# A change to a kernel

A Trainium2 kernel in raw Bass. Each change is traced through the code before it is run; then its result is given, and at the end why.

## The inputs

From the reference program:

~~~python
D_MODEL = 1024
BATCH = 1
SEQ = 1024
DEPTH = 1
HEAD_DIM = 64
Q_BLOCK = 128
CONV_WIDTH = 3
CONV_CH = 256
DSA_HEADS = 4
IDX_HEADS = 4
IDX_DIM = 64
DSA_TOPK_MAX = 256
FOX_HEADS = 4
SWA_HEADS = 4
SWA_KV_HEADS = 2
WINDOW = 128
N_BRANCH = 4
BRANCH_WIDTH = 256
D_FF = -(-8 * D_MODEL // (3 * 256)) * 256
RMS_EPS = 1e-6
N_MOD = 6
IN_SIZES = (
    CONV_CH, CONV_CH, CONV_CH,
    DSA_HEADS * HEAD_DIM, HEAD_DIM, HEAD_DIM,
    IDX_HEADS * IDX_DIM, IDX_DIM, IDX_HEADS,
    FOX_HEADS * HEAD_DIM, FOX_HEADS * HEAD_DIM, FOX_HEADS * HEAD_DIM, FOX_HEADS,
    SWA_HEADS * HEAD_DIM, SWA_KV_HEADS * HEAD_DIM, SWA_KV_HEADS * HEAD_DIM,
    N_BRANCH * D_MODEL,
)
IN_WIDTH = sum(IN_SIZES)
kernel_name = "hybrid_gated_parallel_mixers"
_drawn_inputs = setup_inputs
def setup_inputs(seed: int = 0) -> dict:
    key = jax.random.key(seed)
    ks = jax.random.split(key, 16)
    nrm = lambda k, shape, s: jax.random.normal(k, shape, jnp.float32) * s
    return {
        "x": nrm(ks[0], (BATCH, SEQ, D_MODEL), 1.0),
        "c": nrm(ks[1], (BATCH, D_MODEL), 1.0),
        "w_ada": nrm(ks[2], (DEPTH, D_MODEL, N_MOD * D_MODEL), 0.5 * D_MODEL ** -0.5),
        "b_ada": nrm(ks[3], (DEPTH, N_MOD * D_MODEL), 0.02),
        "norm_g": 1.0 + nrm(ks[4], (DEPTH, 4, D_MODEL), 0.05),
        "w_in": nrm(ks[5], (DEPTH, D_MODEL, IN_WIDTH), D_MODEL ** -0.5),
        "conv_w": nrm(ks[6], (DEPTH, CONV_WIDTH, CONV_CH), CONV_WIDTH ** -0.5),
        "fox_bias": 2.0 + nrm(ks[7], (DEPTH, FOX_HEADS), 0.5),
        "swa_sinks": nrm(ks[8], (DEPTH, SWA_HEADS), 0.5),
        "w_branch": nrm(ks[9], (DEPTH, N_BRANCH, BRANCH_WIDTH, D_MODEL), BRANCH_WIDTH ** -0.5),
        "w_o": nrm(ks[10], (DEPTH, D_MODEL, D_MODEL), D_MODEL ** -0.5),
        "w_gate": nrm(ks[11], (DEPTH, D_MODEL, D_FF), D_MODEL ** -0.5),
        "w_up": nrm(ks[12], (DEPTH, D_MODEL, D_FF), D_MODEL ** -0.5),
        "w_down": nrm(ks[13], (DEPTH, D_FF, D_MODEL), D_FF ** -0.5),
    }
def setup_inputs(seed=0):
    import zlib
    import numpy as np
    out = dict(_drawn_inputs(seed))
    spreads = {}
    factors = {'fox_bias': 2.905, 'swa_sinks': 8.0}
    for name, (base, spread) in spreads.items():
        noise = np.random.default_rng([zlib.crc32(name.encode()), seed]).standard_normal(out[name].shape)
        drawn = base * np.exp(spread * noise) if base else spread * noise
        out[name] = __import__('jax').numpy.asarray(drawn.astype(out[name].dtype))
    for name, factor in factors.items():
        out[name] = (out[name] * factor).astype(out[name].dtype)
    return out
~~~

## The kernel

This version passes the check below. Parts that the changes do not touch are left out, as marked.

~~~python
from contextlib import ExitStack, contextmanager
import concourse.bass as bass
from concourse import mybir
F32 = mybir.dt.float32
F32R = mybir.dt.float32r
BF16 = mybir.dt.bfloat16
ALU = mybir.AluOpType
ACT = mybir.ActivationFunctionType
P = 128
D = 1024
L = 1024
KT = D // P
TT = L // P
HALF = 512
HD = 64
HEADS = 4
BW = 256
BT = BW // P
# ... lines 19 to 21 left out
TOPK = min(256, L // 4)
KB0 = TOPK // P
WINDOW = 128
EPS = 1e-6
SCORE_ROUNDS, SWA_ROUNDS = 3, (5, 7)
BIG = 1e30
TAKEN = -3e38
# ... lines 29 to 36 stand in the diff
PIECES = (0, 3, 1, 5, 2, 4)
SLOTS = 6
OPERANDS, STEPS = 18, 14
STEP_BANK = (0, 1, 0, 1, 2, 3, 1)
STEP_NEW = (True, True, False, False, True, True, True)
# ... lines 42 to 48 left out
U_FOX, U_SWA, U_DSA = 0, HEADS * TT, HEADS * TT + TT
O_FOX, O_SWA, O_DSA = 0, 2 * TT, 3 * TT
MIX0 = 1
class Order:
    def __init__(self, eng, sem):
        self.eng, self.sem, self.base, self.k = eng, sem, 0, 0
# ... lines 55 to 63 left out
    def loop(self, n, per):
        start = self.base + self.k
        with self.eng.Fori(0, n) as i:
# ... lines 67 to 70 left out
def build(nc, x, w_z, w_v, w_gates, w_o, w_ffn, w_ada, cols, rows, per_head, consts, window_bias, distance, out):
    with ExitStack() as ctx:
        def sb(name, shape, dt=F32):
            return ctx.enter_context(nc.sbuf_tensor(name, shape, dt))
        def sem(name):
            return ctx.enter_context(nc.semaphore(name))
        h_t = sb("h_t", [P, 2, KT, L], F32R)
        w_t_at = nc.sbuf_base
        h_t_at = w_t_at - 2 * KT * L * 4
        w_t = sb("w_t", [P, 2, 2, GT], F32R)
        y_t_at = nc.sbuf_base
        y_t = sb("y_t", [P, 2, 2, BT, L], F32R)
        raw = sb("raw", [P, 2, GT])
        region_a_at = nc.sbuf_base
        region_a = sb("region_a", [P, 8 * L])
        region_b_at = nc.sbuf_base
        region_b = sb("region_b", [P, 8 * L])
        region_c_at = nc.sbuf_base
        region_c = sb("region_c", [P, 2 * L])
        region_d_at = nc.sbuf_base
        region_d = sb("region_d", [P, L])
# ... lines 92 to 110 left out
        stack_a = nc.alloc_sbuf_tensor_at("stack_a", [P, 4, L], F32R, offset=region_a_at)
        odd_lo = nc.alloc_sbuf_tensor_at("odd_lo", [P, L], F32R, offset=region_d_at)
        wide_a = nc.alloc_sbuf_tensor_at("wide_a", [P, 8, L], F32R, offset=region_a_at)
        wide_b = nc.alloc_sbuf_tensor_at("wide_b", [P, 4, 4, HALF], F32R, offset=region_b_at)
        slot_c = nc.alloc_sbuf_tensor_at("slot_c", [P, L], F32R, offset=region_c_at)
        h_f = nc.alloc_sbuf_tensor_at("h_f", [P, 2, KT, L], F32, offset=h_t_at)
        w_f = nc.alloc_sbuf_tensor_at("w_f", [P, 4 * GT], F32, offset=w_t_at)
        y_f = nc.alloc_sbuf_tensor_at("y_f", [P, 2, 2, BT, L], F32, offset=y_t_at)
        ya_back = nc.alloc_sbuf_tensor_at("ya_back", [P, BT, L], F32, offset=y_t_at + BT * L * 4)
        ps = ctx.enter_context(nc.psum_tensor("ps", [P, 8, HALF], F32))
        ya_dram = nc.dram_tensor("ya_dram", (P, BT, L), F32, kind="Internal").ap()
        key_dram = nc.dram_tensor("key_dram", (HD, 2, L), F32, kind="Internal").ap()
        mix_dram = nc.dram_tensor("mix_dram", (P, KT, L), F32, kind="Internal").ap()
        x1_dram = nc.dram_tensor("x1_dram", (P, TT, D), F32, kind="Internal").ap()
# ... lines 125 to 135 left out
        conv_z = region_a[:, 4 * L:4 * L + L + 2]
# ... lines 137 to 142 left out
        raw_v = region_b[:, TT * VN:TT * VN + KT * VN]
        ada_raw = [region_b[:, i * D:(i + 1) * D] for i in range(3)]
        ada_sum2 = region_b[:, TT * VN:TT * VN + 4 * D].rearrange("p (c n) -> p c n", c=4)
        x1 = region_b[:, :].rearrange("p (t n) -> p t n", t=8)
# ... lines 147 to 152 stand in the diff
        prj = region_d[:, HALF:L]
        act2 = [sig, prj]
        def y_hi(buf):
            return y_t[:, buf, 0]
        def y_lo(buf):
            return y_t[:, buf, 1]
        vw = y_t[:, :, :, :, :].rearrange("p a b c n -> p (a b c n)")
        vw_hi_flat, vw_lo_flat = vw[:, 0:KT * VN], vw[:, 4 * L:4 * L + KT * VN]
        vw_hi, vw_lo = (v.rearrange("p (k n) -> p k n", k=KT) for v in (vw_hi_flat, vw_lo_flat))
        vw_half = [slice(i * KT // 2 * VN, (i + 1) * KT // 2 * VN) for i in range(2)]
        ys = [vw[:, i * L:(i + 1) * L] for i in range(8)]
        lo_c, lo_d = [region_c[:, i * L:(i + 1) * L] for i in range(2)], region_d[:, :]
        stacks = {T_IDX: ("q", (ys[0], ys[1]), (lo_c[0], lo_c[0])),
                  T_IDX + 1: ("q", (ys[2], ys[3]), (lo_c[1], lo_c[1])),
                  T_IDX + 2: ("keys of two", (ys[4], ys[6]), (ys[5], ys[7])),
                  T_FOX: ("q", (stack_a[:, 0], stack_a[:, 1]), (lo_d, lo_d)),
# ... lines 169 to 181 stand in the diff
        slot_hi, slot_lo = [s[:, 0:HALF] for s in slot_of], [s[:, HALF:L] for s in slot_of]
        slot_f = [w_f[:, n * L + HALF:(n + 1) * L] for n in range(SLOTS - 1)] + [region_c[:, HALF:L]]
        raw_at = [raw[:, 0, 0:D], raw[:, 1, 0:D], region_d[:, :]]
        def h_block(kh, half):
# ... lines 186 to 191 left out
        t1, t1_f = b12, tuple(h_f[:, a, 0:4, HALF:L] for a in range(2))
# ... lines 193 to 204 left out
        def operand(n):
# ... lines 206 to 211 left out
            src = raw_at[b if s in (4, 5) else a]
            return src[:, HALF:L] if s in (2, 4, 6) else src[:, 0:HALF]
# ... lines 214 to 217 left out
        rows_of = [slice(0, HD), slice(HD, P)]
        def lo_halves(T):
            return 2 * sum(t < T for t in stack_order)
# ... lines 221 to 244 left out
        s_zf = sem("s_zf")
        s_z_lo = sem("s_z_lo")
        s_moved = {T: sem(f"s_moved{T}") for T in stacks }
        s_lo_odd = sem("s_lo_odd")
        s_lo_even = sem("s_lo_even")
        s_key_out = sem("s_key_out")
        s_key_in = sem("s_key_in")
# ... lines 252 to 276 left out
        s_table = sem("s_table")
        s_ys_hi = sem("s_ys_hi")
        s_ys = sem("s_ys")
        s_mix = sem("s_mix")
        s_row_sums = sem("s_row_sums")
# ... lines 282 to 287 stand in the diff
        s_oroot = sem("s_oroot")
        s_x1 = sem("s_x1")
        s_silu2 = sem("s_silu2")
# ... lines 291 to 318 left out
        fox_units = [("fox", b, 2 * pair + j) for pair in range(2) for b in reversed(range(TT)) for j in range(2)]
        swa_units = [("swa", b, None) for b in range(TT)]
        dsa_units = [("dsa", b, h) for b in reversed(range(TT)) for h in range(HEADS)]
        units = fox_units + swa_units + dsa_units
        def group_of(u):
            kind, b, h = units[u]
            if kind == "fox":
                return O_FOX + h // 2 * TT + TT - 1 - b, h % 2 == 0, h % 2 == 1
            if kind == "swa":
# ... lines 328 to 331 left out
        def group_turned(u, y):
            kind, b, h = units[u]
            src = group_bank(u)[:, BW:2 * BW].rearrange("p (c n) -> p c n", c=BT)
            q = slice(b * P, (b + 1) * P)
            if kind == "fox":
                return y[:, h // 2, q], src[:, 0]
            return y[:, :, q], src
# ... lines 339 to 343 left out
        def z_dest(T, half):
            c = slice(half * HALF, (half + 1) * HALF)
            if T < T_FOX:
                return z[:, (0, 1, 2, 3, 0, 2)[T - T_CONV], c], 1.0
            if T < T_AFS:
# ... lines 349 to 352 left out
        def stack_scale(T):
            return HD ** -0.5 if stacks[T][0] == "q" and T >= T_FOX else 1.0
        def stack_parts(T):
            _, hi, lo = stacks[T]
            return list(zip(rows_of, hi, lo))
        def score_units(n):
            every = [(b, h) for b in range(KB0, TT) for h in range(HEADS)]
            last = 2 * (T_FOX - T_CONV) - 5
# ... lines 361 to 367 stand in the diff
        afs = [("A", T_AFS), ("F", T_AFS + KT), ("S", T_AFS + 2 * KT)]
        block = ctx.enter_context(nc.Block())
        @block.sync
        def _(sp):
# ... lines 372 to 374 left out
            def ada_load(n, chunk, k):
                if n >= 3:
                    sp.wait_ge(s_ada_used, n - 2)
                src = w_ada[chunk, k] if k < KT else rows[chunk // 3:chunk // 3 + 1, :].partition_broadcast(P)
                sp.dma_start(ada_raw[n % 3], src).then_inc(s_ada[n % 3], 16)
            def tile_load(T, src, i=0, step=0):
                if T >= 2:
                    sp.wait_ge(s_w_lo, T - 1 + i * step)
                sp.dma_start(raw[:, T % 2, 0:src.shape[-1]], src).then_inc(s_raw[T % 2], 16)
# ... lines 384 to 394 left out
            for T in range(T_AFS):
                tile_load(T, w_z[T])
                if T == T_CONV + 2:
                    sp.wait_ge(s_z_lo, lo_halves(T_CONV))
                    for i, place in enumerate((stacks[T_IDX + 2][1][1], stacks[T_IDX + 2][2][1])):
                        sp.dma_start(key_dram[:, i, :], place[rows_of[1]].bitcast(F32)).then_inc(s_key_out, 16)
                if T == T_FOX:
# ... lines 402 to 404 left out
            for j in range(2):
                tile_load(T_AFS + j, w_gates[j])
            sp.wait_ge(s_logit, U_SWA)
            sp.dma_start(region_d[:, :], window_bias).then_inc(s_table, 16)
            sp.wait_ge(s_of, O_SWA)
# ... lines 410 to 427 stand in the diff
                sp.wait_ge(s, n)
                sp.dma_start(z[:, dt], mix_dram[:, dt, :]).then_inc(s_refill[dt >= 4], 16)
            for row in range(2):
                sp.dma_start(g_row[row], rows[2 + row:3 + row, :].partition_broadcast(P)).then_inc(s_rows, 16)
            for k in range(KT):
                for late in range(ADA_CUT[k], ADA_CUT[k + 1]):
                    ada_load(2 * KT + late, *ADA_LATE[late])
                T = T_GD + 2 + k
                tile_load(T, w_gates[3 * KT + T - T_GD] if T < T_WO else w_o[T - T_WO])
            for T in range(T_WO + 2, T_FFN):
                tile_load(T, w_o[T - T_WO])
# ... lines 439 to 442 left out
            for j, m in enumerate(FFN_FIRST):
# ... lines 444 to 447 left out
                tile_load(T_FFN + j, w_ffn[m])
# ... lines 449 to 469 left out
            with sp.Fori(1, FG - 1) as i:
# ... lines 471 to 481 left out
        def _(pe):
# ... lines 483 to 486 left out
            def tile_half(o, slot, half, k0=0, n=KT, m_hi=h_hi, m_lo=h_lo, read=None, between=None):
                for k in range(n):
# ... lines 489 to 492 left out
                    if read is not None:
                        mm.then_inc(read, 1)
                    if between is not None:
                        between(k)
# ... lines 497 to 538 left out
            def z_half(T, half):
# ... lines 540 to 542 left out
                if e >= 2:
                    pe.wait_ge(s_zf, e - 1)
                if T - 1 in stacks:
                    pe.wait_ge(s_z_lo, lo_halves(T - 1) + half + 1)
                tile_half(ps[:, half, :], T % 2, half).then_inc(s_z, 1)
            def z_group(T0, n):
                for T in range(T0, T0 + n):
                    z_half(T, 0)
                    z_half(T, 1)
            def wo_part(t, half, k):
                hi, lo = wo_at[k]
                tok, c = slice(t * P, (t + 1) * P), slice(half * HALF, (half + 1) * HALF)
                mm = product(ps[:, WO_BANK[t] + half, :], h_hi[:, k, tok], h_lo[:, k, tok], hi[:, c], lo[:, c],
# ... lines 556 to 572 left out
            z_group(T_IDX, T_CONV - T_IDX)
            for n in range(2 * (T_FOX - T_CONV)):
                z_half(T_CONV + n // 2, n % 2)
                for r, b, h in score_units(n):
                    if r == 0:
                        pe.wait_ge(s_z_lo, lo_halves(T_CONV))
                        for T in range(T_IDX, T_CONV):
                            pe.wait_ge(s_moved[T], 32)
# ... lines 581 to 598 left out
            def logits(u):
                kind, b, h = units[u]
# ... lines 601 to 604 left out
                if kind == "swa":
# ... lines 606 to 610 left out
                else:
                    if u == U_DSA + 2:
                        pe.wait_ge(s_moved[T_DSA + 1], 32)
                    if kind == "fox":
                        Tq, keys_of = T_FOX + h // 2, fox_keys[h // 2]
                    else:
                        Tq, keys_of = T_DSA + h // 2, dsa_keys
                    masked = kind == "fox" or b < KB0
# ... lines 619 to 623 left out
                            mm = pe.matmul(o[:, q], ident_b[:, :], tri_b[:, :], start=False, stop=True,
                                           skip_group_check=True)
                mm.then_inc(s_logit, 1)
            def turn(u):
# ... lines 628 to 633 stand in the diff
                blocks = [2 * hh + c for hh in range(HEADS) for c in ((0, 1) if b else (1,))] \
                    if kind == "swa" else range(b + 1)
                for c in blocks:
                    mm = pe.transpose(ps[:, c // 4, (c % 4) * P:(c % 4 + 1) * P],
                                      lg[u % 2][:, c * P:(c + 1) * P], ident)
                mm.then_inc(s_t, 1)
            def values(u):
                kind, b, h = units[u]
# ... lines 642 to 646 left out
                if kind == "swa":
                    cs = (0, 1) if b else (1,)
                    parts = [(hh, [(2 * hh + c, b - 1 + c, VS + hh // 2 * HD) for c in cs]) for hh in range(HEADS)]
                elif kind == "fox":
# ... lines 651 to 653 left out
                for col, terms in parts:
                    for n, (c, block_, v0) in enumerate(terms):
# ... lines 656 to 658 left out
            def turn_out(u):
                g, _, last = group_of(u)
# ... lines 661 to 663 left out
                for c in range(1 if units[u][0] == "fox" else BT):
# ... lines 665 to 667 left out
            def attention(u0, n, gate=None):
# ... lines 669 to 688 left out
                for _ in beside:
                    pass
            def gate_beside(T):
                if T is None:
                    for _ in range(5):
# ... lines 694 to 703 left out
            def gate_first(T, buf):
                for half in range(2):
                    tile_half(ps[:, 2 + half, :], T % 2, half, KT, BT, y_hi(buf), y_lo(buf)).then_inc(s_z, 1)
            z_group(T_FOX, 2)
            forget_sums(0)
            z_group(T_FOX + 2, 2)
            pe.wait_ge(s_forget, 2)
            pe.wait_ge(s_moved[T_FOX], 32)
            pe.wait_ge(s_moved[T_FOX + 2], 32)
# ... lines 713 to 716 left out
            z_group(T_SWA, 1)
            forget_sums(2)
            z_group(T_SWA + 1, 2)
            pe.wait_ge(s_forget, 4)
            pe.wait_ge(s_zf, 2 * T_AFS)
            pe.wait_ge(s_moved[T_FOX + 1], 32)
            pe.wait_ge(s_moved[T_FOX + 3], 32)
            pe.wait_ge(s_lo_odd, 64)
            pe.wait_ge(s_lo_even, 32)
            attention(U_FOX + 2 * TT, 2 * TT + TT, T_AFS)
            pe.wait_ge(s_pt, U_DSA)
            pe.wait_ge(s_of, O_DSA)
            def gate_tile(T, buf, i=0, read=None, between=None):
# ... lines 730 to 735 stand in the diff
            def gate_pairs(T0, buf, n=KT // 2):
                with pe.Fori(0, n) as i:
                    for j in range(2):
                        gate_tile(T0 + j, buf, i)
            pe.wait_ge(s_ya, 1)
            gate_first(T_AFS, 0)
            gate_tile(T_AFS + 1, 0)
# ... lines 743 to 759 stand in the diff
                                   start=True, stop=True)
                mm.then_inc(s_row_sums, 1)
            pe.wait_ge(s_ada_used, ADA_G1)
            row_sums(0)
            def column_sums(k):
                for c in range(2):
                    mm = pe.matmul(ps[:, 7, c * KT + k:c * KT + k + 1], ada_sum2[:, 1 + c, k * P:(k + 1) * P],
# ... lines 767 to 773 stand in the diff
                if k == 0:
                    pe.wait_ge(s_g_row, 1)
                    for half in range(2):
                        wo_part(2, half, k)
                    for half in range(2):
                        pe.wait_ge(s_zf, 2 * T_WO - 1 + half)
# ... lines 780 to 813 left out
            def first_half(j, half):
# ... lines 815 to 817 left out
                if j >= 2:
                    hi, lo = wide_a[:, 2 * (j - 2)], wide_a[:, 2 * (j - 2) + 1]
                else:
                    hi, lo = w_t[:, (T_FFN + j) % 2, 0], w_t[:, (T_FFN + j) % 2, 1]
                c = slice(half * HALF, (half + 1) * HALF)
                for k in range(KT):
                    w = slice(k * P, (k + 1) * P)
                    mm = product(ps[:, 2 * up + n % 2, :], hi[:, w], lo[:, w], h_hi[:, k, c], h_lo[:, k, c],
# ... lines 826 to 845 left out
            def step(i, g, s):
# ... lines 847 to 859 left out
                hi, lo, new = slot_hi[n % SLOTS], slot_lo[n % SLOTS], STEP_NEW[s]
                for k in range(KT // 2):
                    w = slice(k * P, (k + 1) * P)
                    mm = product(ps[:, 4 * g + STEP_BANK[s], :], hi[:, w], lo[:, w], m_hi[:, k], m_lo[:, k],
# ... lines 864 to 903 left out
            with pe.Fori(1, FG - 1) as i:
# ... lines 905 to 907 left out
        def _(act):
            order = Order(act, act_order)
            def split_hi(T, i=0, step=0, n=None):
                act.wait_ge(s_raw[T % 2], 16 * (T // 2 + 1) + i * (8 * step))
                if T >= 2:
                    act.wait_ge(s_z, 2 * (T - 1) + i * (2 * step))
                n = n or width(T)
                act.activation(w_t[:, T % 2, 0, 0:n], raw[:, T % 2, 0:n], ACT.Copy).then_inc(s_w_hi, 1)
            def z_half(T, half):
                if half == 0:
                    split_hi(T + 1)
                act.wait_ge(s_z, 2 * T + half + 1)
                if T in stacks:
                    c = slice(half * HALF, (half + 1) * HALF)
                    if T == T_FOX and half == 0:
                        act.wait_ge(s_conv, BT)
                    if T == T_FOX + 2 and half == 0:
                        act.wait_ge(s_key_out, 32)
                    for rows_, dst, _ in stack_parts(T):
                        ins = act.activation(dst[rows_, c], ps[rows_, half, :], ACT.Copy, scale=stack_scale(T))
                    ins.then_inc(s_zf, 1)
# ... lines 929 to 933 left out
                dst, scale = z_dest(T, half)
                act.activation(dst, ps[:, half, :], ACT.Copy, scale=scale).then_inc(s_zf, 1)
            def z_group(T0, n):
                for T in range(T0, T0 + n):
                    z_half(T, 0)
                    z_half(T, 1)
# ... lines 940 to 948 left out
            def square_sum(src, col, squares):
                order.then_wait(act.activation(squares, src, ACT.Square, accum_out=stat[:, col:col + 1]))
# ... lines 951 to 973 left out
            for t in range(1, TT + 1):
# ... lines 975 to 978 left out
                if t == 3:
                    split_hi(0)
# ... lines 981 to 987 left out
            z_group(T_IDX, T_CONV - T_IDX)
            for half in range(2 * (T_FOX - T_CONV)):
# ... lines 990 to 996 left out
            z_group(T_FOX, T_SWA - T_FOX)
            def group_hi(u):
                g, _, last = group_of(u)
# ... lines 1000 to 1006 stand in the diff
                g, first, _ = group_of(u)
                s = u % 2
                act.wait_ge(s_neg, u + 1)
                if first and g >= 4:
                    act.wait_ge(s_y_tok, g - 3)
                if kind == "swa":
# ... lines 1013 to 1017 left out
                else:
                    w = lg[s][:, 0:(b + 1) * P]
                    col = h % 2 if kind == "fox" else h
                    act.activation(w, w, ACT.Exp, bias=neg[:, s, 0:1],
                                   accum_out=den[:, g % 4, col:col + 1]).then_inc(s_exp, 1)
            def attention(u0, n):
                end = u0 + n
                exponentials(u0)
                for u in range(u0, end):
                    kind, b, h = units[u]
                    if u + 1 < end:
                        exponentials(u + 1)
# ... lines 1030 to 1035 stand in the diff
                    else:
                        dst, src = pt[u % 2][:, 0:(b + 1) * P], bank[:, 0:(b + 1) * P]
                    act.activation(dst, src, ACT.Copy).then_inc(s_pt, 1)
                    if u >= u0 + 2:
# ... lines 1040 to 1044 left out
            z_group(T_SWA, T_AFS - T_SWA)
            attention(U_FOX + 2 * TT, 2 * TT + TT)
            act.wait_ge(s_ya_in, 16 * BT)
            act.activation(y_hi(0), ya_back[:, :, :], ACT.Copy).then_inc(s_ya_hi, 1)
            def gate_tile(T, m, i=0, halves=(0, 1), bank=0):
                for half in halves:
                    act.wait_ge(s_z, i * 4 + (2 * T + half + 1))
                    act.wait_ge(s_mix, i * 4 + (MIX0 + m + half))
                    act.activation(sig, ps[:, bank + half, :], ACT.Sigmoid)
                    act.activation(prj, ps[:, 2 + half, :], ACT.Copy).then_inc(s_zf, 1)
            def gate_pairs(T0, m0, n=KT // 2):
                with act.Fori(0, n) as i:
                    for j in range(2):
                        split_hi(T0 + j + 1, i, 2, GT)
                        gate_tile(T0 + j, m0 + 2 * j, i)
            def wo_hi(k):
                T = T_WO + k
                act.wait_ge(s_raw[T % 2], 16 * (T // 2 + 1))
                if 2 <= k < 4:
                    act.wait_ge(s_z, 2 * T_WO)
                if k >= 4:
                    act.wait_ge(s_mix_lo, 2 * (k - 4) + 1)
                act.activation(wo_at[k][0], raw[:, T % 2, 0:D], ACT.Copy).then_inc(s_w_hi, 1)
            def mix_hi(dt):
                act.wait_ge(s_mix, MIX0 + 6 * KT + 2 * (dt + 1))
                act.wait_ge(s_h_read, dt + 1)
                act.activation(h_hi[:, dt], z[:, dt], ACT.Copy).then_inc(s_mix_hi, 1)
            def gate_pairs_begun(T0, m0, n=KT // 2):
                split_hi(T0 + 1, n=GT)
                gate_tile(T0, m0, bank=4)
                split_hi(T0 + 2, n=GT)
                gate_tile(T0 + 1, m0 + 2)
                gate_pairs(T0 + 2, m0 + 4, n - 1)
# ... lines 1078 to 1085 stand in the diff
            gate_tile(T_WO - 2, 8 * KT - 4)
            wo_hi(0)
            wo_hi(1)
            gate_tile(T_WO - 1, 8 * KT - 2, halves=(0,))
            for k in range(4):
                mix_hi(k)
            gate_tile(T_WO - 1, 8 * KT - 2, halves=(1,))
# ... lines 1093 to 1099 left out
            def first_split(j):
# ... lines 1101 to 1104 left out
                dst = w_t[:, T % 2, 0, 0:D] if j < 2 else wide_a[:, 2 * (j - 2)]
                act.activation(dst, raw[:, T % 2, 0:D], ACT.Copy).then_inc(s_w_hi, 1)
            first_split(0)
            first_split(1)
            def o_root(t):
                act.wait_ge(s_z, 2 * (T_WO + t + 1))
# ... lines 1111 to 1179 left out
            def a_hi(i, v):
                act.wait_ge(s_act, count(i, 4, v + 1))
                act.activation(quarter(y_hi(0), *LATE[v]), quarter(act_lo, *LATE[v]), ACT.Copy).then_inc(s_act_hi, 1)
# ... lines 1183 to 1215 left out
            def first_a_hi(n):
                act.wait_ge(s_a, n + 1)
                act.activation(y_hi(0)[:, n % 2, n // 2 * HALF:(n // 2 + 1) * HALF], act2[n % 2],
# ... lines 1219 to 1249 left out
            with act.Fori(1, FG - 1) as i:
# ... lines 1251 to 1257 left out
        def _(pool):
            order = Order(pool, pool_order)
            pool.memset(eps[:, :], EPS).then_inc(s_mix, 1)
            def split_lo(T, i=0, step=0, n=None):
                n = n or width(T)
                pool.wait_ge(s_w_hi, T + 1 + i * step)
                pool.tensor_tensor(w_t[:, T % 2, 1, 0:n], raw[:, T % 2, 0:n],
                                   w_t[:, T % 2, 0, 0:n].bitcast(F32), ALU.subtract).then_inc(s_w_lo, 1)
# ... lines 1266 to 1275 left out
            for t in range(TT):
                h_lo_part(2 * t)
                h_lo_part(2 * t + 1)
                if t == 2:
                    split_lo(0)
            def stack_moves(T):
                kind, hi, lo = stacks[T]
                if kind == "k":
                    pool.wait_ge(s_zf, 2 * T + 2)
                    moves = [(hi[i], hi[i], i) for i in range(2)]
                else:
                    pool.wait_ge(s_z_lo, lo_halves(T) + 2)
                    moves = [(hi[0], lo[0], 0), (hi[1], lo[1], 1)] if kind == "q" else [(p, p, 0) for p in (hi[0], lo[0])]
                for dst, src, i in moves:
                    pool.dma_start(dst[rows_of[1 - i]], src[rows_of[i]]).then_inc(s_moved[T], 16)
            def lo_moves(pair):
                T = T_FOX + 2 + pair
                lo = stacks[T][2][0]
                pool.wait_ge(s_z_lo, lo_halves(T) + 2)
                if pair == 0:
                    pool.wait_ge(s_moved[T_FOX + 1], 32)
                else:
                    pool.wait_ge(s_logit, 2 * TT)
                for half_rows in rows_of:
                    pool.dma_start(odd_lo[half_rows], lo[rows_of[1]]).then_inc(s_lo_odd, 16)
                pool.wait_ge(s_lo_odd, 32 * (pair + 1))
                pool.dma_start(lo[rows_of[1]], lo[rows_of[0]]).then_inc(s_lo_even, 16)
            for T in range(1, T_AFS + 1):
                split_lo(T)
                if T - 1 in s_moved:
                    stack_moves(T - 1)
                if T - 1 in (T_FOX + 2, T_FOX + 3):
                    lo_moves(T - 1 - T_FOX - 2)
            def gate_tile(T, dt, first, i=0):
                for half in range(2):
                    c = slice(half * HALF, (half + 1) * HALF)
                    pool.wait_ge(s_zf, i * 4 + (2 * T + half + 1))
                    mix = z[:, i * 2 + dt, c]
                    if first:
                        pool.tensor_tensor(mix, sig, prj, ALU.mult).then_inc(s_mix, 1)
                    else:
                        order.then_wait(pool.tensor_tensor(sig, sig, prj, ALU.mult))
                        pool.tensor_tensor(mix, mix, sig, ALU.add).then_inc(s_mix, 1)
            def gate_pairs(T0, first, n=KT // 2):
                with order.loop(n, 0 if first else 4) as i:
                    for j in range(2):
                        split_lo(T0 + j + 1, i, 2, GT)
                        gate_tile(T0 + j, j, first, i)
            def wo_lo(k):
                T = T_WO + k
                hi, lo = wo_at[k]
# ... lines 1327 to 1329 left out
                pool.tensor_tensor(lo, raw[:, T % 2, 0:D], hi.bitcast(F32), ALU.subtract).then_inc(s_w_lo, 1)
            pool.wait_ge(s_ya_hi, 1)
            pool.tensor_tensor(y_lo(0), ya_back[:, :, :], y_hi(0).bitcast(F32), ALU.subtract).then_inc(s_ya, 1)
            gate_pairs(T_AFS, True)
            pool.wait_ge(s_ys_hi, 1)
            pool.tensor_tensor(y_lo(0), y_s, y_hi(0).bitcast(F32), ALU.subtract).then_inc(s_ys, 1)
# ... lines 1336 to 1352 stand in the diff
                    pool.wait_ge(s_refill[0], 48)
                gate_tile(T_GD + j, j, False)
            pool.wait_ge(s_refill[1], 64)
            with order.loop(KT // 2 - 2, 4) as i:
                for j in range(2):
                    split_lo(T_GD + 2 + j + 1, i, 2, GT)
                    gate_tile(T_GD + 2 + j, 2 + j, False, i)
            split_lo(T_WO - 1, n=GT)
            gate_tile(T_WO - 2, KT - 2, False)
            wo_lo(0)
            wo_lo(1)
            gate_tile(T_WO - 1, KT - 1, False)
            for k in range(2, KT):
                wo_lo(k)
            def first_split_lo(j):
                T = T_FFN + j
                pool.wait_ge(s_w_hi, T + 1)
                if j < 2:
                    hi, lo = w_t[:, T % 2, 0, 0:D], w_t[:, T % 2, 1, 0:D]
                else:
                    hi, lo = wide_a[:, 2 * (j - 2)], wide_a[:, 2 * (j - 2) + 1]
                pool.tensor_tensor(lo, raw[:, T % 2, 0:D], hi.bitcast(F32), ALU.subtract).then_inc(s_w_lo, 1)
# ... lines 1375 to 1396 left out
            def combine(i, g, k, ahead=0):
                a, b = (raw_at[p] for p in PAIR[g])
                low, high = slice(0, HALF), slice(HALF, L)
# ... lines 1400 to 1439 left out
            def first_a_lo(n):
                c = slice(n // 2 * HALF, (n // 2 + 1) * HALF)
                pool.wait_ge(s_a_hi, n + 1)
                pool.tensor_tensor(y_lo(0)[:, n % 2, c], act2[n % 2], y_hi(0)[:, n % 2, c].bitcast(F32),
# ... lines 1444 to 1453 left out
            with pool.Fori(1, FG - 1) as i:
# ... lines 1455 to 1462 left out
        def _(dve):
# ... lines 1464 to 1467 left out
            def ada(n, k, dst):
                dve.wait_ge(s_ada[n % 3], 16 * (n // 3 + 1))
                src, s = ada_raw[n % 3], silu_c[:, k:k + 1] if k < KT else 1.0 / P
                if k == 0:
                    ins = dve.tensor_scalar(dst, src, s, None, ALU.mult)
                else:
                    dve.wait_ge(s_ada_used, n - (2 if 2 * KT <= n < ADA_G1 else 0))
                    ins = dve.scalar_tensor_tensor(dst, src, s, dst, ALU.mult, ALU.add)
# ... lines 1476 to 1526 left out
            dve.wait_ge(s_fln, 1)
            order.then_wait(dve.scalar_tensor_tensor(lf[:, 2, :], lf[:, 0, :], 0.0, lf[:, 1, :], ALU.min,
                                                     ALU.subtract))
# ... lines 1530 to 1537 stand in the diff
                ins.then_inc(s_z_lo, 1)
            def stack_lo(T):
                for half in range(2):
                    stack_lo_half(T, half)
            for T in range(T_IDX, T_CONV):
                stack_lo(T)
            def top_k(blocks, n):
# ... lines 1545 to 1547 left out
                with dve.Fori(0, n):
                    for i, b in enumerate(blocks):
                        dve.max(top8[:, i, :], sc_at[b])
                    dve.drain()
                    for i, b in enumerate(blocks):
# ... lines 1553 to 1574 left out
            for c in range(BT):
                dve.wait_ge(s_zf, 2 * (T_CONV + 2 * c + 2))
                dve.tensor_tensor(conv_z[:, 2:L + 2], z[:, 2 * c], z[:, 2 * c + 1], ALU.mult).then_inc(s_prod, 1)
                dve.wait_ge(s_prod, c + 1)
                order.wait()
                order.then_wait(dve.tensor_scalar(pt[c], conv_z[:, 0:L], conv_w[:, c, 0:1], None, ALU.mult))
                for k in (1, 2):
                    order.then_wait(dve.scalar_tensor_tensor(pt[c], conv_z[:, k:L + k], conv_w[:, c, k:k + 1],
                                                             pt[c], ALU.mult, ALU.add))
            for c in range(BT):
                dve.wait_ge(s_zf, 2 * (T_CONV + 5 + c))
# ... lines 1586 to 1592 left out
            def forget_sums(h0):
                for j in range(2):
                    dve.wait_ge(s_fp, h0 + j + 1)
                    for b in range(TT):
                        src = ps[:, 4 + 2 * j + b // 4, (b % 4) * P:(b % 4 + 1) * P]
                        dst = forget[:, j, b * P:(b + 1) * P]
                        if b == 0:
                            ins = dve.tensor_copy(dst, src)
                        else:
                            ins = dve.tensor_scalar(dst, src, forget[:, j, b * P - 1:b * P], None, ALU.add)
                        if b < TT - 1:
                            order.then_wait(ins)
                    ins.then_inc(s_forget, 1)
                dve.wait_ge(s_forget, h0 + 2)
            def dsa_bias(u):
# ... lines 1608 to 1614 stand in the diff
                    order.mark(dve.scalar_tensor_tensor(spare[:, 0:n], dist, slope, sc_at[b], ALU.mult, ALU.add))
            def group_norm(u):
                kind, b, h = units[u]
                g, _, last = group_of(u)
                if not last:
                    return
                nh = 2 if kind == "fox" else HEADS
                dve.wait_ge(s_pv, u + 1)
                d, r = den[:, g % 4, 0:nh], rec[:, g % 2, 0:nh]
                if kind == "swa":
# ... lines 1625 to 1631 left out
            def group_lo(u):
                kind, b, h = units[u]
                g, _, last = group_of(u)
                if not last:
                    return
                if kind == "swa":
                    dve.wait_ge(s_turned, g + 1)
                    dst, src = group_turned(u, y_s)
# ... lines 1640 to 1647 stand in the diff
                s, w = u % 2, (b + 1) * P
                o = logits_ps(u)
                dve.wait_ge(s_logit, u + 1)
                if u >= 2:
                    dve.wait_ge(s_t, u - 1)
                if kind == "swa":
                    if u == U_SWA:
                        dve.wait_ge(s_table, 16)
                    for hh in range(HEADS):
                        ins = dve.tensor_tensor_reduce(
                            window_cols(lg[s], b)[:, hh], window_cols(o, b)[:, hh],
                            window_cols(region_d[:, :], b)[:, hh], 1.0, TAKEN, ALU.add, ALU.max,
# ... lines 1660 to 1666 left out
                if kind == "dsa":
                    order.wait()
                bias = spare[:, 0:w] if kind == "dsa" else forget[:, h % 2, 0:w]
# ... lines 1670 to 1673 left out
            def attention(u0, n):
                end = u0 + n
                dsa = units[u0][0] == "dsa"
# ... lines 1677 to 1694 left out
            for T in range(T_FOX, T_SWA):
                stack_lo(T)
                if T == T_FOX + 1:
# ... lines 1698 to 1704 left out
            attention(U_FOX + 2 * TT, 2 * TT + TT)
            top_k(range(KB0, TT), rounds - rounds_done[KB0])
            top_k(range(KB0 + 1, TT), rounds - rounds_done[TT - 1])
# ... lines 1708 to 1718 stand in the diff
            dve.wait_ge(s_rows, 32)
            def g_rows(j):
                dve.wait_ge(s_row_sums, j + 1)
                sums = ps[:, 4 + 2 * j:6 + 2 * j, :].rearrange("p a n -> p (a n)")
# ... lines 1723 to 1775 left out
            def t_rest(T):
# ... lines 1777 to 1779 left out
                hi, lo = t_of[T]
                dve.tensor_tensor(lo, t_f_of[T][1], hi.bitcast(F32), ALU.subtract).then_inc(s_t_lo[T], 1)
# ... lines 1782 to 1815 left out
            def sums(i, g, s):
# ... lines 1817 to 1822 left out
                def add(dst, src, bank):
                    dve.tensor_tensor(dst, ps[:, 4 * g + bank, :], src, ALU.add).then_inc(s_u, 1)
# ... lines 1825 to 1841 left out
            def product(i, v):
# ... lines 1843 to 1845 left out
                if v == 0:
                    dve.wait_ge(s_step, count(i, STEPS, 10))
                    src = ps[:, 4, :]
                else:
                    dve.wait_ge(s_u, count(i, 12, 6 + {1: 3, 2: 4, 3: 6}[v]))
                    src = at
                dve.tensor_tensor(at, src, quarter(act_hi, f, half), ALU.mult).then_inc(s_act, 1)
            def a_rest(i, v):
                dve.wait_ge(s_act_hi, count(i, 4, v + 1))
                dve.tensor_tensor(quarter(y_lo(0), *LATE[v]), quarter(act_lo, *LATE[v]),
                                  quarter(y_hi(0), *LATE[v]).bitcast(F32), ALU.subtract).then_inc(s_act_lo, 1)
            def ffn_group(i, last):
# ... lines 1858 to 1872 left out
                for q in range(2 * TT):
                    c, t = down_order(q, last)
                    so_far = z[:, t, c * HALF:(c + 1) * HALF]
                    src = ps[:, q % (8 if last else 4), :]
                    dve.wait_ge(s_y, i * 16 + (q + 1))
                    dve.tensor_tensor(src if last else so_far, src, so_far, ALU.add).then_inc(s_yf, 1)
                    if last and c and t >= 1:
                        y_norm(t - 1)
            with dve.Fori(1, FG - 1) as i:
# ... lines 1882 to 1888 left out
def _host():
# ... lines 1890 to 1895 left out
    dist = i - j + P
    window = np.stack([np.where((dist >= 0) & (dist < WINDOW), -(2.0 ** -(h + 1)) * dist, -BIG)
                       for h in range(HEADS)], 1).astype(f).reshape(P, HEADS * 2 * P)
    distance = -(i + (L - P) - np.arange(L)[None, :]).astype(f)
    return consts, window, distance
def kernel(x, c, w_ada, b_ada, norm_g, w_in, conv_w, fox_bias, swa_sinks, w_branch, w_o, w_gate, w_up, w_down):
# ... lines 1902 to 1930 left out
    w_gates = np.stack(gates)
# ... lines 1932 to 1947 left out
    consts, window, distance = _host()
    feeds = {"x": x[0], "w_z": w_z, "w_v": w_v, "w_gates": w_gates, "w_o": w_ot, "w_ffn": w_ffn, "w_ada": w_adat,
             "cols": cols, "rows": rows, "per_head": per_head, "consts": consts, "window_bias": window,
             "distance": distance}
    nc = bacc.Bacc("TRN2", target_bir_lowering=False, num_devices=1)
    arrays, args = {}, {}
    for name, a in feeds.items():
        a = np.ascontiguousarray(a)
        arrays[f"in_{name}"] = a
        args[name] = nc.dram_tensor(f"in_{name}", a.shape, mybir.dt.from_np(a.dtype), kind="ExternalInput").ap()
    args["out"] = nc.dram_tensor("out", (L, D), F32, kind="ExternalOutput").ap()
    build(nc, **args)
    r = run_bass_kernel_spmd(nc, [arrays], core_ids=[0])
    return r.results[0]["out"].reshape(1, L, D)
~~~

## The check

Each version is built for the chip and then run in the instruction-level simulator with its race detector on. The run must end, and the outputs must be finite and agree with the reference within bounds. A version can fail by a data race, a semaphore race, a deadlock, NaN or inf, wrong values, a read of memory that it has not written, or a refusal by the build. The simulator fills memory that was never written with NaN and refuses most reads of bytes that still belong to an earlier tile. The race detector takes semaphore waits and drains, with what follows from them, as order. Queue order serves between TensorE's matmuls and transposes, except in the row-tile case below; on another engine it does not order a compute instruction's write after an earlier compute instruction's read, whatever the distance. It also counts as data races, when nothing orders them, two engines on one PSUM bank and 32-partition quadrant, reads included; two matmuls from different row tiles of one tiling mode into one bank and quadrant; and two Pool instructions in which different Q7 cores both read or both write the same 16 partitions, the cores being counted from each operand's start partition. A wait on an engine's compute instruction covers its earlier compute instructions. Most reads of SBUF or PSUM bytes last written under another tensor's name are refused, padding included.

## Change 1, to the kernel above

~~~diff
--- before.py
+++ after.py
@@ -29,8 +29,9 @@
 VD, VF, VS, VWI, VFF = 0, 64, 320, 448, 452
 VN = 456
 T_IDX, T_CONV, T_FOX, T_SWA, T_AFS = 0, 3, 9, 13, 16
-T_DSA = T_AFS + 3 * KT
-T_GD = T_DSA + 2
+T_DSA = T_AFS + 3 * KT - 1
+T_LAST = T_DSA + 2
+T_GD = T_LAST + 1
 T_WO = T_GD + KT
 T_FFN = T_WO + KT
 GT = (KT + BT) * P
@@ -147,6 +148,7 @@
         ada_sum1 = region_c[:, :].rearrange("p (c n) -> p c n", c=2)
         forget = ada_sum1
         y_s = region_c[:, :].rearrange("p (c n) -> p c n", c=BT)
+        far = region_c[:, L:2 * L]
         g_row = [region_c[:, 0:L], region_c[:, L:2 * L]]
         h_tmp = region_d[:, :]
         sig = region_d[:, 0:HALF]
@@ -169,13 +171,13 @@
                   T_FOX + 1: ("q", (stack_a[:, 3], ys[0]), (lo_d, lo_d)),
                   T_FOX + 2: ("k", (ys[5], ys[7]), (stack_a[:, 2], stack_a[:, 2])),
                   T_FOX + 3: ("k", (ys[1], ys[2]), (ys[3], ys[3])),
-                  T_DSA: ("q", (ys[0], ys[1]), (lo_c[0], lo_c[0])),
-                  T_DSA + 1: ("q", (ys[2], ys[3]), (lo_c[1], lo_c[1]))}
+                  T_DSA: ("q", (ys[4], ys[5]), (lo_c[0], lo_c[0])),
+                  T_DSA + 1: ("q", (ys[6], ys[7]), (lo_c[0], lo_c[0]))}
         idx_keys = (ys[4], ys[4]), (ys[5], ys[5])
         dsa_keys = (stack_a[:, 1], stack_a[:, 1]), (stack_a[:, 2], stack_a[:, 2])
         fox_keys = [(stacks[T_FOX + 2 + i][1], (stacks[T_FOX + 2 + i][2][0], odd_lo[:, :])) for i in range(2)]
         stack_order = sorted(stacks)
-        wo_at = [(ys[2 * k], ys[2 * k + 1]) for k in range(4)] + [(wide_a[:, 2 * k], wide_a[:, 2 * k + 1]) for k in range(4)]
+        wo_at = [(ys[k], ys[k + 1]) for k in (4, 6, 0, 2)] + [(wide_a[:, 2 * k], wide_a[:, 2 * k + 1]) for k in range(4)]
         waste = w_t[:, :, :, D:GT]
         w_flat = w_t[:, :, :, :].rearrange("p a b n -> p (a b n)")
         slot_of = [w_flat[:, n * L:(n + 1) * L] for n in range(SLOTS - 1)] + [slot_c[:, :]]
@@ -282,6 +284,7 @@
         s_g_row = sem("s_g_row")
         s_h_read = sem("s_h_read")
         s_spill = sem("s_spill")
+        s_spill_last = sem("s_spill_last")
         s_refill = [sem("s_refill_first"), sem("s_refill_rest")]
         s_mix_hi = sem("s_mix_hi")
         s_mix_lo = sem("s_mix_lo")
@@ -361,7 +364,7 @@
             upto = [len(every) * max(m, 0) // last for m in range(last + 1)] + [len(every)] * 5
             return [(i, *every[i]) for i in range(upto[n - 1] if n else 0, upto[n])]
         def gate_tiles(T):
-            return T_AFS <= T < T_DSA or T_GD <= T < T_WO
+            return T_AFS <= T < T_DSA or T_LAST <= T < T_WO
         def width(T):
             return GT if gate_tiles(T) else D
         branch_buf = {"A": 0, "F": 1, "S": 0, "D": 1}
@@ -410,18 +413,22 @@
             sp.wait_ge(s_ya_out, 16 * BT)
             for ch in range(BT):
                 sp.dma_start(ya_back[:, ch], ya_dram[:, ch, :]).then_inc(s_ya_in, 16)
-            with sp.Fori(0, 3 * KT // 2 - 1) as i:
+            with sp.Fori(0, 3 * KT // 2 - 2) as i:
                 for j in range(2):
                     tile_load(T_AFS + 2 + j, w_gates[i * 2 + (2 + j)], i, 2)
+            tile_load(T_DSA - 1, w_gates[3 * KT - 2])
             tile_load(T_DSA, w_z[T_AFS])
             tile_load(T_DSA + 1, w_z[T_AFS + 1])
+            sp.wait_ge(s_ys, 1)
+            sp.dma_start(far, distance).then_inc(s_table, 16)
+            tile_load(T_LAST, w_gates[3 * KT - 1])
             for dt in range(1, KT):
                 sp.wait_ge(s_mix, MIX0 + 2 * (2 * KT + dt + 1))
-                sp.dma_start(mix_dram[:, dt, :], z[:, dt]).then_inc(s_spill, 16)
-            sp.dma_start(region_d[:, :], distance).then_inc(s_table, 16)
+                sp.dma_start(mix_dram[:, dt, :], z[:, dt]).then_inc(s_spill if dt < KT - 1 else s_spill_last, 16)
             for j in range(2):
                 tile_load(T_GD + j, w_gates[3 * KT + j])
-            sp.wait_ge(s_spill, 16 * (KT - 1))
+            sp.wait_ge(s_spill, 16 * (KT - 2))
+            sp.wait_ge(s_spill_last, 16)
             after = U_DSA + HEADS * TT
             for dt, (s, n) in enumerate(((s_logit, after), (s_logit, after), (s_lg, after), (s_t, after - 1), (s_t, after),
                                          (s_pv, after - 1), (s_pv, after)), 1):
@@ -628,6 +635,8 @@
                 kind, b, h = units[u]
                 if u in (U_FOX, U_DSA):
                     pe.wait_ge(s_z_lo, lo_halves(T_SWA if u == U_FOX else T_GD))
+                    if u == U_DSA:
+                        pe.wait_ge(s_zf, 2 * T_GD)
                 pe.wait_ge(s_exp, u + 1)
                 if u >= 1:
                     pe.wait_ge(s_pt, u)
@@ -730,6 +739,8 @@
                 pe.wait_ge(s_w_lo, i * 2 + (T + 1))
                 for half in range(2):
                     pe.wait_ge(s_zf, i * 4 + (2 * T + half - 1))
+                    if T == T_LAST:
+                        pe.wait_ge(s_z_lo, lo_halves(T_DSA + 1) + half + 1)
                     tile_half(ps[:, half, :], T % 2, half, read=read if half else None,
                               between=None if half else between)
                     tile_half(ps[:, 2 + half, :], T % 2, half, KT, BT, y_hi(buf), y_lo(buf)).then_inc(s_z, 1)
@@ -743,17 +754,19 @@
             gate_pairs(T_AFS + 2, 0, KT // 2 - 1)
             gate_pairs(T_AFS + KT, 1)
             pe.wait_ge(s_ys, 1)
-            gate_pairs(T_AFS + 2 * KT, 0)
-            z_group(T_DSA, T_GD - T_DSA)
+            gate_pairs(T_AFS + 2 * KT, 0, KT // 2 - 1)
+            gate_tile(T_DSA - 1, 0)
+            z_group(T_DSA, 2)
+            gate_tile(T_LAST, 0)
             pe.wait_ge(s_moved[T_DSA], 32)
             pe.wait_ge(s_key_in, 64)
             attention(U_DSA, HEADS * TT, T_GD)
             pe.wait_ge(s_pt, U_DSA + HEADS * TT)
             pe.wait_ge(s_of, O_DSA + TT)
-            gate_first(T_GD, 1)
-            gate_tile(T_GD + 1, 1)
-            gate_pairs(T_GD + 2, 1, KT // 2 - 2)
-            gate_tile(T_WO - 2, 1)
+            gate_first(T_GD, 0)
+            gate_tile(T_GD + 1, 0)
+            gate_pairs(T_GD + 2, 0, KT // 2 - 2)
+            gate_tile(T_WO - 2, 0)
             def row_sums(j):
                 for c in range(2):
                     mm = pe.matmul(ps[:, 4 + 2 * j + c, :], ones, ada_sum2[:, 3 * j, c * HALF:(c + 1) * HALF],
@@ -767,7 +780,7 @@
                                    ones[:, 0:1], start=True, stop=True)
                 if k == KT - 1:
                     mm.then_inc(s_mod, 1)
-            gate_tile(T_WO - 1, 1, read=s_h_read, between=column_sums)
+            gate_tile(T_WO - 1, 0, read=s_h_read, between=column_sums)
             for k in range(KT):
                 pe.wait_ge(s_w_lo, T_WO + k + 1)
                 pe.wait_ge(s_mix_lo, k + 1)
@@ -1000,7 +1013,7 @@
                 if not last or units[u][0] == "swa":
                     return
                 act.wait_ge(s_turned, g + 1)
-                dst, src = group_turned(u, y_hi(1))
+                dst, src = group_turned(u, y_hi(1 if units[u][0] == "fox" else 0))
                 act.activation(dst, src, ACT.Copy).then_inc(s_o_hi, 1)
             def exponentials(u):
                 kind, b, h = units[u]
@@ -1030,6 +1043,8 @@
                     act.wait_ge(s_t, u + 1)
                     if u >= u0 + 2:
                         act.wait_ge(s_pv, u - 1)
+                    if u == U_DSA + 1:
+                        act.wait_ge(s_spill_last, 16)
                     bank = ps[:, 0:2, :].rearrange("p a n -> p (a n)")
                     if kind == "swa":
                         dst, src = window_cols(pt[u % 2], b), window_cols(bank, b)
@@ -1078,8 +1093,12 @@
             gate_pairs_begun(T_AFS, 0)
             act.activation(y_hi(0), y_s, ACT.Copy).then_inc(s_ys_hi, 1)
             gate_pairs(T_AFS + KT, 2 * KT)
-            gate_pairs(T_AFS + 2 * KT, 4 * KT)
-            z_group(T_DSA, T_GD - T_DSA)
+            gate_pairs(T_AFS + 2 * KT, 4 * KT, KT // 2 - 1)
+            split_hi(T_DSA)
+            gate_tile(T_DSA - 1, 6 * KT - 4)
+            z_group(T_DSA, 2)
+            split_hi(T_GD)
+            gate_tile(T_LAST, 6 * KT - 2)
             attention(U_DSA, HEADS * TT)
             gate_pairs_begun(T_GD, 6 * KT, KT // 2 - 1)
             split_hi(T_WO - 1, n=GT)
@@ -1336,17 +1355,20 @@
             pool.wait_ge(s_mix, MIX0 + 2 * KT)
             gate_pairs(T_AFS + KT, False)
             pool.wait_ge(s_mix, MIX0 + 4 * KT)
-            gate_pairs(T_AFS + 2 * KT, False)
-            for T in range(T_DSA + 1, T_GD + 1):
-                split_lo(T)
-                if T == T_DSA + 1:
-                    pool.wait_ge(s_key_out, 32)
-                    pool.wait_ge(s_spill, 16 * (KT - 1))
-                    for i, dst in enumerate((dsa_keys[0][0], dsa_keys[1][0])):
-                        for half_rows in rows_of:
-                            pool.dma_start(dst[half_rows], key_dram[:, i, :]).then_inc(s_key_in, 16)
-                if T - 1 in s_moved:
-                    stack_moves(T - 1)
+            gate_pairs(T_AFS + 2 * KT, False, KT // 2 - 1)
+            split_lo(T_DSA)
+            gate_tile(T_DSA - 1, KT - 2, False)
+            split_lo(T_DSA + 1)
+            stack_moves(T_DSA)
+            split_lo(T_LAST)
+            pool.wait_ge(s_key_out, 32)
+            pool.wait_ge(s_spill, 16 * (KT - 2))
+            for i, dst in enumerate((dsa_keys[0][0], dsa_keys[1][0])):
+                for half_rows in rows_of:
+                    pool.dma_start(dst[half_rows], key_dram[:, i, :]).then_inc(s_key_in, 16)
+            stack_moves(T_DSA + 1)
+            split_lo(T_GD)
+            gate_tile(T_LAST, KT - 1, False)
             for j in range(2):
                 split_lo(T_GD + j + 1, n=GT)
                 if j == 1:
@@ -1530,8 +1552,8 @@
             def stack_lo_half(T, half):
                 c = slice(half * HALF, (half + 1) * HALF)
                 dve.wait_ge(s_zf, 2 * T + half + 1)
-                if T == T_FOX + 1 and half == 0:
-                    dve.wait_ge(s_moved[T_FOX], 32)
+                if T in (T_FOX + 1, T_DSA + 1) and half == 0:
+                    dve.wait_ge(s_moved[T - 1], 32)
                 for rows_, hi, lo in stack_parts(T):
                     ins = dve.scalar_tensor_tensor(lo[rows_, c], ps[rows_, half, :], stack_scale(T),
                                                    hi[rows_, c].bitcast(F32), ALU.mult, ALU.subtract)
@@ -1608,7 +1630,7 @@
                 _, b, h = units[u]
                 n = (b + 1) * P
                 slope = 2.0 ** -(HEADS + 1 + h)
-                dist = region_d[:, L - n:L]
+                dist = far[:, L - n:L]
                 if b < KB0:
                     order.mark(dve.tensor_scalar(spare[:, 0:n], dist, slope, None, ALU.mult))
                 else:
@@ -1640,8 +1662,8 @@
                     dve.tensor_copy(dst, src).then_inc(s_of, 1)
                 else:
                     dve.wait_ge(s_o_hi, (g if kind == "fox" else g - TT) + 1)
-                    dst, src = group_turned(u, y_lo(1))
-                    hi, _ = group_turned(u, y_hi(1))
+                    dst, src = group_turned(u, y_lo(1 if kind == "fox" else 0))
+                    hi, _ = group_turned(u, y_hi(1 if kind == "fox" else 0))
                     dve.tensor_tensor(dst, src, hi.bitcast(F32), ALU.subtract).then_inc(s_of, 1)
             def biased(u):
                 kind, b, h = units[u]
@@ -1708,11 +1730,11 @@
             assert all(n == rounds for n in rounds_done.values())
             for b in range(KB0, TT):
                 order.mark(dve.tensor_scalar(sc_at[b], sc_at[b], TAKEN / 2, -BIG, ALU.is_gt, ALU.mult))
-            for T in range(T_DSA, T_GD):
+            for T in range(T_DSA, T_LAST):
                 stack_lo(T)
             order.wait()
             dve.wait_ge(s_table, 32)
-            dve.wait_ge(s_spill, 16 * (KT - 1))
+            dve.wait_ge(s_spill, 16 * (KT - 2))
             attention(U_DSA, HEADS * TT)
             for late, (chunk, k) in enumerate(ADA_LATE):
                 ada(2 * KT + late, k, ada_sum2[:, chunk - 2])
~~~

### Trace

1. The diff, hunk by hunk.
 - Constants: `T_DSA` 40→39, new `T_LAST` = 41, and `T_GD` stays 42.
 - `far` = `region_c[:, L:2L]`.
 - The `T_DSA` stacks move to `ys[4..7]`, with `lo_c[0]` used twice; `wo_at` is permuted.
 - New semaphore `s_spill_last`.
 - `gate_tiles` covers 16..38 and 41..49.
 - SP: shorter load loop, explicit loads of 38 to 41, `distance` into `far`, last spill on its own semaphore.
 - PE: `turn` gets an `s_zf` wait, `gate_tile` gets an `s_z_lo` wait for `T_LAST`, the gate of dt 7 moves behind the two z tiles, and the D branch uses buffer 0.
 - ACT: `group_hi` buffer 0 for DSA, a spill wait at `U_DSA + 1`, and `split_hi(T_GD)` before `gate_tile(T_LAST)`.
 - Pool: splits, moves and key loads are reordered around the delayed gate.
 - DVE: wait on `s_moved[T_DSA]`, `far` for the distances, buffer choice, and the spill count.

2. Tile numbering. The SP loop runs `3 * KT // 2 - 2` = 10 trips of two. The first trip loads tiles 18 and 19 from `w_gates[2]` and `[3]`, a middle trip (i = 5) loads 28 and 29, and the last (i = 9) loads 36 and 37 from `[20]` and `[21]`. Then 38 comes from `[22]`, 39 and 40 from `w_z[16]` and `w_z[17]`, and 41 from `[23]`. Each tile is loaded once, so the source indices agree with dt = 0..7 of branch S.

3. `s_mix` counts. The memset of `eps` gives 1, branch A gives 16, F gives 16. S without its last tile gives 14, making 47 after tile 38. Tile 41 adds two more: 49. ACT's `gate_tile(T_LAST, 6 * KT - 2)` waits for 1 + 46 + half, which is 47 and then 48. That matches. `gate_tile(T_DSA - 1, 6 * KT - 4)` waits for 45 and 46, which also matches.

4. Is `far` written while `y_s` is still needed? SP has `sp.wait_ge(s_ys, 1)` first. `s_ys` comes from Pool's subtract reading `y_s`, which itself waits on `s_ys_hi`, ACT's read of the same bytes. Both readers are finished, so the load is ordered. The second stack no longer uses `lo_c[1]`, so nothing in the printed stacks writes there. DVE waits `s_table` ≥ 32 before reading `far`. Closed.

5. Is `lo_c[0]` overwritten by stack 40 before it has been moved away for stack 39? DVE now has `if T in (T_FOX + 1, T_DSA + 1) and half == 0: dve.wait_ge(s_moved[T - 1], 32)`. Pool performs `stack_moves(T_DSA)` right after `split_lo(T_DSA + 1)`, and that move needs only `s_z_lo` of tile 39. The moves carry the low rows out, so the reuse has its wait.

6. PE banks for tile 41: `gate_tile` half 0 waits `s_zf` ≥ 2·41 − 1 = 81, meaning ACT has read half 0 of tile 40. The new `s_z_lo` wait covers DVE's read of the same bank. Half 1 waits 82 and the next count. Banks 2 and 3 were last read for tile 38, an earlier `s_zf`. These are covered.

7. ACT order around the delayed tile. The lines are `split_hi(T_DSA)`, `gate_tile(T_DSA - 1, ...)`, `z_group(T_DSA, 2)`, `split_hi(T_GD)`, `gate_tile(T_LAST, ...)`. In `z_group`, `z_half(39, 0)` does `split_hi(40)` and `z_half(40, 0)` does `split_hi(41)`. Then comes `split_hi(42)`: `act.wait_ge(s_raw[T % 2], 16 * (T // 2 + 1))` is `s_raw[0]` ≥ 16·22 = 352. Even tiles 0..40 are 21 loads, giving 336. So tile 42's load itself must be complete before ACT goes on. Who issues it, and when?

8. SP order at this place: `tile_load(T_LAST, ...)`, then `for dt in range(1, KT)` with `sp.wait_ge(s_mix, MIX0 + 2 * (2 * KT + dt + 1))`, and only after that loop `for j in range(2): tile_load(T_GD + j, ...)`. For dt = 1 the wait is 1 + 36 = 37; for dt = 4, 43; for dt = 6, 47, reached after tile 38. For dt = 7 it is 1 + 48 = 49. SP cannot issue the load of 42 before `s_mix` is 49.

9. Who brings `s_mix` from 47 to 49? Pool's `gate_tile(T_LAST, KT - 1, False)`. It waits `s_zf` ≥ 2·41 + half + 1 = 83, which is ACT's `prj` copy in `gate_tile(T_LAST, ...)`. ACT issues that only after `split_hi(42)`. Pool is held a second time: its `split_lo(T_GD)` stands before its `gate_tile(T_LAST)` and waits `s_w_hi` ≥ 43, which only ACT's `split_hi(42)` can give.

10. The ring is therefore: ACT at `s_raw[0]` ≥ 352 needs SP's load of 42; SP at `s_mix` ≥ 49 needs Pool's mix of tile 41; Pool needs `s_w_hi` 43 and `s_zf` 83 from ACT. Could another increment break it? The passing counts are exact: `gate_pairs_begun(T_GD, 6 * KT, ...)` expects 49 at the start of branch D, so no spare `s_mix` increments exist. The printed SP sequence for tile 42 holds one load, and the raw slot index admits no other. The ring does not open.

11. Did the former order have this hazard? There `gate_pairs(T_AFS + 2 * KT, 4 * KT)` completed all of S, bringing 49, before ACT reached `split_hi(42)` inside `z_half(41, 0)`. SP's wait was then met. The delayed gate with the split placed in front creates the dependency.

12. Remaining places, briefly. Pool's key loads wait `s_spill` ≥ 96 for six spills, reached with dt = 6, so they do not join the ring. Two spills sharing `s_spill` are awaited only at the full total of 96, which suits the Trainium skill's DMA page on completion counts of 16. The layout of `z` and of `pt` is left out, so the claim that only dt = 7 overlaps the early attention buffers cannot be tested. The moves to `ys[4..7]` come after branch F's products have finished, since ACT's tile 39 writes wait on a later `s_z`. The D branch's use of buffer 0 and the new `wo_at` order come after the stopping point.

13. Weighing: no race is shown before tile 41, while the ring of steps 7 to 10 holds on every schedule, since each engine takes its own waits in program order. The forecast is that SP, ACT and Pool stop around tiles 41 and 42, with PE and DVE stalling behind them.

Verdict before the run: it deadlocks (chance of passing: 3 in 100).

### Result

The version deadlocked.

~~~text
DeadlockException: Deadlock detected!
simulate(): machine quiescent with 16 timeline(s) still parked — deadlock:
  core 0 I-202: parked on SemWait { wait: SyncWait { sync_type: semaphore, id: 179, ant_name: Some("s_mix"), wait_mode: sem_ge_imm, wait_value: Some(49), wait_reg: None }, receive_overhead_ns: 0 }
  core 0 I-3361: parked on SemWait { wait: SyncWait { sync_type: semaphore, id: 136, ant_name: Some("s_zf"), wait_mode: sem_ge_imm, wait_value: Some(84), wait_reg: None }, receive_overhead_ns: 12 }
  core 0 I-6636: parked on SemWait { wait: SyncWait { sync_type: semaphore, id: 114, ant_name: Some("s_raw0"), wait_mode: sem_ge_imm, wait_value: Some(352), wait_reg: None }, receive_overhead_ns: 4 }
  core 0 I-7768: parked on SemWait { wait: SyncWait { sync_type: semaphore, id: 118, ant_name: Some("s_w_hi"), wait_mode: sem_ge_imm, wait_value: Some(43), wait_reg: None }, receive_overhead_ns: 35 }
[cut]
~~~

## Trying a fix

Steps 7 to 10 found it: SP at `s_mix` 49, ACT at `s_raw0` 352, Pool at `s_w_hi` 43; `s_zf` 84 fits PE's `turn`. The message is cut. Loading tile 42 before the last spill opens the ring and keeps both early splits.

~~~diff
--- before.py
+++ after.py
@@ -424,8 +424,9 @@
             tile_load(T_LAST, w_gates[3 * KT - 1])
             for dt in range(1, KT):
+                if dt == KT - 1:
+                    for j in range(2):
+                        tile_load(T_GD + j, w_gates[3 * KT + j])
                 sp.wait_ge(s_mix, MIX0 + 2 * (2 * KT + dt + 1))
                 sp.dma_start(mix_dram[:, dt, :], z[:, dt]).then_inc(s_spill if dt < KT - 1 else s_spill_last, 16)
-            for j in range(2):
-                tile_load(T_GD + j, w_gates[3 * KT + j])
             sp.wait_ge(s_spill, 16 * (KT - 2))
             sp.wait_ge(s_spill_last, 16)
~~~

SP now needs only `s_mix` 47 and `s_w_lo` 41 and 42 before loading tiles 42 and 43, all reached before Pool's `split_lo(T_GD)`. ACT then gets `s_raw[0]` 352, and `s_mix` 49 follows. Those `s_w_lo` waits protect both raw slots, and load counts stay the same. The remaining risk is a hidden race after tile 41, in the left-out attention banks or buffers; the refill waits suggest only `pt[1]` shares dt 7. Chance of passing: 80 in 100.

The patched version passed the check.

The run confirms the repair in the simulator; the patched version was not run on a chip. The patch cures the fault: the loads of tiles 42 and 43 no longer stand behind the last spill. It adds no order, since that spill's `s_mix` wait already implied `s_w_lo` 42, and gives up nothing of the change. That dt 7 shares only `pt[1]` was inferred from the refill waits, as the layout is left out.

## Why change 1 failed

The deciding rule comes from the code: each engine takes its waits in program order, so a ring of them that no other increment can meet never opens. Before the change, ACT's copies and Pool's mixes for branch S all stood before their splits of tile 42, so SP's same order was harmless. The Trainium skill's page on hangs names unsatisfiable semaphore waits as a cause, so a chip would hang too (not run).

The trace in hindsight. The forecast was right, and by the real cause. Steps 7 to 10 decided it, and the message confirms the three waits; the 336 is counted from the code.

Step 4 is false in "so nothing in the printed stacks writes there": `T_IDX + 1` still has `(lo_c[1], lo_c[1])`. That write comes long before `far` is loaded, so the closure stands.

Step 11 overstates in saying that ACT's `gate_pairs` brought 49 before ACT reached `split_hi(42)`. ACT only issued the copies, and Pool's last mix could come later. That mix did not need tile 42, so the conclusion of step 11 stands.

Step 12 rightly marked the layout of `z` and `pt` as left out. The pass of the patched version settles its doubts about `z`, `pt`, buffer 0 and `wo_at` for the simulator, though it does not show the layout itself. Step 12 misstates the claim, however: the refill waits suggest that dt 1 to 6 share attention buffers too, and the change needs only that dt 7 shares nothing written before ACT's wait at `U_DSA + 1`. Six spills, not two, share `s_spill`.

To carry over. When work is moved behind a wait, as a tile's compute is here behind the split of the next tile, follow that wait back through each queue that has to meet it, and check that none of them first waits for the result of the delayed work.
